# A change to a kernel

A Trainium2 kernel in raw Bass. Each change is traced through the code before it is run; then its result is given, and at the end why.

## The inputs

From the reference program:

~~~python
D_MODEL = 1024
BATCH = 1
SEQ = 256
DEPTH = 1
CHUNK = 64
Q_BLOCK = 128
DSA_HEADS = 8
DSA_HEAD_DIM = D_MODEL // DSA_HEADS
IDX_HEADS = 8
IDX_DIM = 64
IDX_TOPK_MAX = 256
GLA_HEADS = 4
GLA_DK = D_MODEL // 2 // GLA_HEADS
GLA_DV = D_MODEL // GLA_HEADS
GATE_RANK = 16
GATE_TAU = 16.0
N_EXPERTS = 32
TOP_K = 4
D_FF = D_MODEL
SWIGLU_LIMIT = 7.0
SWIGLU_ALPHA = 1.702
EXPERT_BLOCK = 128
EPS = 1e-6
IN_SIZES = (DSA_HEADS * DSA_HEAD_DIM, DSA_HEADS * DSA_HEAD_DIM, DSA_HEADS * DSA_HEAD_DIM,
            IDX_HEADS * IDX_DIM, IDX_DIM, IDX_HEADS,
            GLA_HEADS * GLA_DK, GLA_HEADS * GLA_DK, GLA_HEADS * GLA_DV, GLA_HEADS * GLA_DV,
            GATE_RANK, D_MODEL, D_MODEL)
IN_WIDTH = sum(IN_SIZES)
kernel_name = 'hybrid_dsa_gla_moe_adaln_block'
_drawn_inputs = setup_inputs
def setup_inputs(seed: int = 0) -> dict:
    key = jax.random.key(seed)
    ks = jax.random.split(key, 24)
    D = D_MODEL
    def nrm(k, shape, scale):
        return jax.random.normal(k, shape, jnp.float32) * scale
    return {
        'x': nrm(ks[0], (BATCH, SEQ, D), 1.0),
        'c': nrm(ks[1], (BATCH, D), 1.0),
        'w_ada': nrm(ks[2], (DEPTH, D, 6 * D), D ** -0.5),
        'b_ada': nrm(ks[3], (DEPTH, 6 * D), 0.02),
        'norm1_g': 1.0 + nrm(ks[4], (DEPTH, D), 0.02),
        'w_in': nrm(ks[5], (DEPTH, D, IN_WIDTH), D ** -0.5),
        'w_gate_lr': nrm(ks[6], (DEPTH, GATE_RANK, GLA_HEADS * GLA_DK), GATE_RANK ** -0.5),
        'b_gate': nrm(ks[7], (DEPTH, GLA_HEADS * GLA_DK), 0.1),
        'gla_norm_g': 1.0 + nrm(ks[8], (DEPTH, GLA_DV), 0.02),
        'w_branch_a': nrm(ks[9], (DEPTH, DSA_HEADS * DSA_HEAD_DIM, D), (DSA_HEADS * DSA_HEAD_DIM) ** -0.5),
        'w_branch_b': nrm(ks[10], (DEPTH, GLA_HEADS * GLA_DV, D), (GLA_HEADS * GLA_DV) ** -0.5),
        'w_out': nrm(ks[11], (DEPTH, D, D), D ** -0.5),
        'norm2_g': 1.0 + nrm(ks[12], (DEPTH, D), 0.02),
        'router_w': nrm(ks[13], (DEPTH, D, N_EXPERTS), D ** -0.5),
        'router_b': nrm(ks[14], (DEPTH, N_EXPERTS), 0.01),
        'w_gate_up': nrm(ks[15], (DEPTH, N_EXPERTS, D, 2 * D_FF), D ** -0.5),
        'b_gate_up': nrm(ks[16], (DEPTH, N_EXPERTS, 2 * D_FF), 0.02),
        'w_down': nrm(ks[17], (DEPTH, N_EXPERTS, D_FF, D), D_FF ** -0.5),
        'b_down': nrm(ks[18], (DEPTH, N_EXPERTS, D), 0.02),
        'final_g': 1.0 + nrm(ks[19], (D,), 0.02),
    }
def setup_inputs(seed=0):
    import zlib
    import numpy as np
    out = dict(_drawn_inputs(seed))
    spreads = {}
    factors = {'gla_norm_g': 3.889,
     'b_gate_up': 6.732,
     'b_down': 8.0,
     'final_g': 7.897,
     'router_b': 3.764}
    for name, (base, spread) in spreads.items():
        noise = np.random.default_rng([zlib.crc32(name.encode()), seed]).standard_normal(out[name].shape)
        drawn = base * np.exp(spread * noise) if base else spread * noise
        out[name] = __import__('jax').numpy.asarray(drawn.astype(out[name].dtype))
    for name, factor in factors.items():
        out[name] = (out[name] * factor).astype(out[name].dtype)
    return out
~~~

## The kernel

This version passes the check below. Parts that the changes do not touch are left out, as marked.

~~~python
import itertools
import math
from contextlib import ExitStack
import concourse.bass as bass
from concourse import mybir
F32 = mybir.dt.float32
I32 = mybir.dt.int32
BF16 = mybir.dt.bfloat16
ALU = mybir.AluOpType
ACT = mybir.ActivationFunctionType
AX = mybir.AxisListType
ds = bass.ds
P = 128
CHUNK = 64
EPS = 1e-6
IDX_DIM = 64
GATE_TAU = 16.0
TOP_K = 4
# ... lines 19 to 24 left out
SLOTS = 64
# ... lines 26 to 59 left out
def hybrid_block(nc, x, c, w_ada, b_ada, norm1_g, w_in, w_gate_lr, b_gate, gla_norm_g, w_branch_a, w_branch_b, w_out,
                 norm2_g, router_w, router_b, w_gate_up, b_gate_up, w_down, b_down, final_g, out):
    _, T, D = x.shape
    TT, KT = T // P, D // P
# ... lines 64 to 69 left out
    E = w_gate_up.shape[1]
    MAXB = E + T * TOP_K // SLOTS
# ... lines 72 to 84 left out
    with ExitStack() as ctx:
        KB = 1024
        base = 16512
        def sb(name, at_kb, shape, dt=F32):
            return nc.alloc_sbuf_tensor_at(name, shape, dt, offset=base + int(at_kb * KB))
        def sem(name):
            return ctx.enter_context(nc.semaphore(name))
# ... lines 92 to 112 left out
        h2 = sb("h2", 112, [P, TT, D])
# ... lines 114 to 136 left out
        sh2 = sb("sh2", 176, [P, D])
# ... lines 138 to 146 left out
        ones = sb("ones", 194.5, [P, P])
        before = sb("before", 195, [P, P])
# ... lines 149 to 181 left out
        rs = small("rs", [P, 8])
# ... lines 183 to 188 left out
        chosen = sb("chosen", 189, [P, TT, 3, E])
# ... lines 190 to 195 left out
        first_slot = small("first_slot", [P, TT])
        steps8 = small("steps8", [P, T // SLOTS])
        over = sb("over", 188.25, [P, E, T // SLOTS])
        rpart = sb("rpart", 98, [P, T])
        u0 = sb("u0", 128, [P, D])
# ... lines 201 to 204 left out
        table = small("table", [1, 2 * (MAXB + 1) + 2 * E + 1], I32)
        ends = [0, MAXB + 1, 2 * (MAXB + 1), 2 * (MAXB + 1) + E, 2 * (MAXB + 1) + 2 * E, 2 * (MAXB + 1) + 2 * E + 1]
        table_e, table_w, table_x, table_used, table_n = (table[0:1, a:b] for a, b in zip(ends, ends[1:]))
        sorts_row = small("sorts_row", [P, E])
        sorts_col = small("sorts_col", [3 * E, 1])
        place_of = small("place_of", [3 * E, E])
        key_row = sb("key_row", 187, [P, E])
        ranks = sb("ranks", 188, [P, TT, E])
        dump = sb("dump", 188.75, [3 * E, E])
        over_col = sb("over_col", 187.25, [3 * E, T // SLOTS])
        by_rank = sb("by_rank", 149.25, [E, E])
        blocks_w = sb("blocks_w", 132, [E, 3 * E])
        first_w = sb("first_w", 132.5, [E, P])
        by_place = sb("by_place", 133, [E, E])
        started = sb("started", 133.25, [3 * E, MAXB + 1])
        blocks_col, key_col, rank_col, place_col, place16, first_col, first1, end_col = (
            sb(n, 149.375 + i / 32, [3 * E, 1]) for i, n in enumerate(
                ("blocks_col", "key_col", "rank_col", "place_col", "place16", "first_col", "first1", "end_col")))
        expert_no = small("expert_no", [3 * E, 1])
        of_block = small("of_block", [3 * E, MAXB + 1])
        primer = small("primer", [P, 14])
        iota = small("iota", [P, SLOTS])
        warm = small("warm", [P, 2])
        param_rows = sb("param_rows", 144, [4 * KT + GH, P])
# ... lines 229 to 234 stand in the diff
        zrow = sb("zrow", 148.25, [1, 512], BF16)
        xg = sb("xg", 128, [P, 4, P])
        gx = sb("gx", 130, [P, 512])
        gcl = sb("gcl", 132, [P, 512])
# ... lines 239 to 242 left out
        sel = sb("sel", 144, [P, TT, SLOTS])
        chosen2 = sb("chosen2", 144.5, [P, TT, 2, SLOTS], BF16)
# ... lines 245 to 254 left out
        esel = sb("esel", 148, [3 * E, SLOTS], BF16)
        final = sb("final", 0, [P, TT, D])
        junk2 = sb("junk2", 132, [P, D])
        landing = [sb(f"landing{i}", at, [P, 2, 2048]) for i, at in enumerate((152, 168, 104))]
        fgl = sb("fgl", 152, [P, D])
        bank = [ctx.enter_context(nc.psum_tensor(f"bank{i}", [P, 512], F32)) for i in range(8)]
        sum_bank = [[bank[6], bank[7]], [bank[0], bank[1]]]
        gu_bank = [bank[4], bank[3]]
        x_bank, a_bank = bank[2], bank[5]
        tile_full = sem("tile_full")
        out_act = sem("out_act")
        out_dve = sem("out_dve")
        piece_in = [sem(f"piece_in{i}") for i in range(NP2)]
        x_in, wsm_in, wgl_in, late_in = (sem(n) for n in ("x_in", "wsm_in", "wgl_in", "late_in"))
        param_in, param_full, param_out = (sem(n) for n in ("param_in", "param_full", "param_out"))
        g2_in, fg_in, brow_in = sem("g2_in"), sem("fg_in"), sem("brow_in")
        modq_ready = sem("modq_ready")
        pool_step, dve_step, act_step = sem("pool_step"), sem("dve_step"), sem("act_step")
        consts_ready = sem("consts_ready")
        gain1_ready = sem("gain1_ready")
        csig_ready, silc_ready, xss_ready, xvar_ready, xroot_ready, xn_ready = (
            sem(n) for n in ("csig_ready", "silc_ready", "xss_ready", "xvar_ready", "xroot_ready", "xn_ready"))
        softp_ready, gsum_ready, gexp_ready, gdiff_ready, gdec_ready, kd_ready = (
            sem(n) for n in ("softp_ready", "gsum_ready", "gexp_ready", "gdiff_ready", "gdec_ready", "kd_ready"))
        rel_used, at_masked, s_ready = sem("rel_used"), sem("at_masked"), sem("s_ready")
        nmx_ready, exp_ready, prob_ready, gsig_ready = sem("nmx_ready"), sem("exp_ready"), sem("prob_ready"), sem("gsig_ready")
        oss_ready, ovar_ready, oroot_ready, yb_ready = (sem(n) for n in ("oss_ready", "ovar_ready", "oroot_ready", "yb_ready"))
        merged_ready, x2_ready, x2ss_ready, x2var_ready, x2root_ready, h2_ready = (
            sem(n) for n in ("merged_ready", "x2_ready", "x2ss_ready", "x2var_ready", "x2root_ready", "h2_ready"))
        ranks_ready, places_ready, wt_full, wt_out = (sem(n) for n in ("ranks_ready", "places_ready", "wt_full", "wt_out"))
        rneg_ready, rexp_ready, chosen_ready, wts_ready, tables_ready = (
            sem(n) for n in ("rneg_ready", "rexp_ready", "chosen_ready", "wts_ready", "tables_ready"))
        unit_landed = [sem(f"unit_landed{n}") for n in range(6)]
        gu_in = [sem(f"gu_in{j}") for j in range(8)]
# ... lines 289 to 296 stand in the diff
        part_ready = [sem(f"part{i}_ready") for i in range(3)]
        left_ready, gate_ready, esel_ready, wpart_ready, scaled_act, scaled_dve = (
            sem(n) for n in ("left_ready", "gate_ready", "esel_ready", "wpart_ready", "scaled_act", "scaled_dve"))
        sel_ready, gath_full, gx_out, gxT_full, xg_out = (
            sem(n) for n in ("sel_ready", "gath_full", "gx_out", "gxT_full", "xg_out"))
        selw_ready, selwT_full, selw_out = sem("selw_ready"), sem("selwT_full"), sem("selw_out")
        gu_full, gcl_ready, ucl_ready, sig_ready, gs_ready, act_ready = (
            sem(n) for n in ("gu_full", "gcl_ready", "ucl_ready", "sig_ready", "gs_ready", "act_ready"))
        actT_full, actT_out, y_full, y_out, sc_full = (
            sem(n) for n in ("actT_full", "actT_out", "y_full", "y_out", "sc_full"))
        numbers_ready, zrow_ready = sem("numbers_ready"), sem("zrow_ready")
        ident16_ready, ypart_ready = sem("ident16_ready"), [sem(f"ypart{i}_ready") for i in range(3)]
        yrest_ready = [sem(f"yrest{i}_ready") for i in range(3)]
        iota_ready, add_done, last_full = sem("iota_ready"), sem("add_done"), sem("last_full")
        fss_ready, fvar_ready, froot_ready, rs_ready, stored = (
            sem(n) for n in ("fss_ready", "fvar_ready", "froot_ready", "rs_ready", "stored"))
        def tile(name):
            return bank[5 if name in ("rt", "br") else NUMBER[name] % 8]
# ... lines 315 to 321 left out
        def wait_out(eng, name):
            eng.wait_ge(out_act if TAKER[name] == "A" else out_dve, OUT_COUNT[name])
        class Steps:
            def __init__(self, eng, own):
                self.eng, self.own, self.count, self.last = eng, own, {}, None
            def __call__(self, ins, signal=None):
                signal = signal or self.own
                ins.then_inc(signal, 1)
# ... lines 330 to 335 left out
        def _(sp):
            def load_expert_piece(e, j):
                if j < 8:
                    w = w_gate_up[0, e, (j // 2) * 2 * P:(j // 2 + 1) * 2 * P, :].rearrange("(p r) n -> p r n", r=2)
                    sp.dma_start(gu_slot[j][:], w[:, j % 2, :]).then_inc(gu_in[j], 16)
                else:
                    i = j - 8
                    w = w_down[0, e, (i // 2) * 4 * P:(i // 2 + 1) * 4 * P, :].rearrange("(p r) n -> p r n", r=4)
                    sp.dma_start(dn_slot[i][:], w[:, 2 * (i % 2):2 * (i % 2) + 2, :]).then_inc(dn_in[i], 16)
# ... lines 345 to 350 left out
            for n, (kind, i, last) in enumerate(PIECES):
                if n >= NP2:
                    wait_read(sp, PIECES[n - NP2][2])
                sp.dma_start(piece[n % NP2][:], piece_source(kind, i)).then_inc(piece_in[n % NP2], 16)
                if n == 3:
                    sp.dma_start(wsm[:, :, 0:96], columns(w_in, col["ki"], 96)).then_inc(wsm_in, 16)
                    sp.dma_start(wsm[:, :, 96:P], columns(w_in, col["lr"], 32)).then_inc(wsm_in, 16)
                if n == 4:
                    for i in range(2):
                        sp.dma_start(wgl[64 * i:64 * i + RANK, :], w_gate_lr[0, :, 2 * i * P:2 * (i + 1) * P]).then_inc(wgl_in, 16)
                if n == 7:
                    sp.dma_start(gng[:], gla_norm_g[0:1, :].to_broadcast([P, DV])).then_inc(late_in, 16)
                    sp.dma_start(wr[:], router_w[0].rearrange("(k p) n -> p k n", p=P)).then_inc(late_in, 16)
                    sp.dma_start(rb[:], router_b[0:1, :]).then_inc(late_in, 16)
                if kind in ("wa", "wb") and (kind, i) != ("wb", 1):
                    wait_tile(sp, "o3")
                    load_expert_piece(0, 8 + 2 * (kind == "wb") + i)
            last_users = [[last for n, (_, _, last) in enumerate(PIECES) if n % NP2 == q][-1] for q in range(NP2)]
            for q in (3, 0, 1, 2):
                wait_read(sp, last_users[q])
                load_expert_piece(0, 2 * q)
                load_expert_piece(0, 2 * q + 1)
                if q == 3:
                    wait_tile(sp, "wb3")
                    land(E - 1, 0)
            second_unit_in_place = [gu_in[1], gu_in[3], gu_in[5], gu_in[7], dn_in[1], dn_in[3]]
            wait_tile(sp, "rp1")
# ... lines 378 to 383 stand in the diff
                return sp.value_load(table_x[0:1, place:place + 1] if isinstance(place, int) else table_x[0:1, ds(place, 1)], min_val=0, max_val=E - 1)
            sp.wait_ge(gath_full, 1)
            sp.wait_ge(left_ready, TT)
            land(E - 1, 2)
            for n in range(3, 6):
                sp.wait_ge(second_unit_in_place[n - 3], 32)
                land(E - 1, n)
            sp.wait_ge(tables_ready, 1)
            def land_first_half(place):
                expert = expert_at(sp.snap(place + 1))
                for n in range(3):
                    sp.wait_ge(second_unit_in_place[n + 3], 16 * place + 16)
                    land(expert, n)
                return expert
            with sp.Fori(1, E - 2) as place:
                expert = land_first_half(place)
                for n in range(3, 6):
                    sp.wait_ge(second_unit_in_place[n - 3], 16 * place + 32)
                    land(expert, n)
            expert = expert_at(E - 1)
            for n in range(3):
                sp.wait_ge(second_unit_in_place[n + 3], 16 * (E - 1))
                land(expert, n)
            free = sp.value_load(table_used[0:1, E - 1:E], min_val=1, max_val=MAXB + 1)
            for j in range(6, 12):
# ... lines 409 to 413 left out
                sp.wait_ge(used, free)
                sp.dma_start(place, src).then_inc(there, 16)
            sp.wait_ge(second_unit_in_place[0], 16 * E)
            sp.dma_start(fgl[:], final_g.rearrange("(a n) -> a n", a=1).to_broadcast([P, D])).then_inc(fg_in, 16)
            for t, q in ((0, 0), (1, 0), (1, 1)):
                cols_ = slice(512 * q, 512 * q + 512)
                sp.wait_ge(scaled_dve if t else scaled_act, q + 1)
                sp.dma_start(out[0, t * P:(t + 1) * P, cols_], final[:, t, cols_]).then_inc(stored, 16)
            sp.wait_ge(stored, 32 * TT)
        @block.gpsimd
        def _(pool):
# ... lines 425 to 451 left out
            pool.dma_start(sc2g[:], norm2_g[0:1, :].to_broadcast([P, D])).then_inc(g2_in, 16)
# ... lines 453 to 455 left out
            for n, dst in ((2, gt1), (3, sh2), (4, fgb)):
                pool.dma_start(dst[:], b_ada[0:1, n * D:(n + 1) * D].to_broadcast([P, D])).then_inc(brow_in, 16)
# ... lines 458 to 464 left out
            pool.dma_start(shift_store[:], sh2[0:1, :]).then_inc(shift_out, 16)
            pool.wait_ge(shift_out, 16)
            pool.dma_start(shc[:], shift_store[0].rearrange("(k p) -> p k", p=P), allow_slow_non_contiguous=True).then_inc(shc_in, 16)
# ... lines 468 to 482 left out
            for i in range(3):
                group = sorts_col[E * i:E * (i + 1), :]
                for first, sign in ((-1, 1), (E - 2, -1)):
                    step.settle()
                    step(nc.gpsimd.affine_select(out=group, in_=group, compare_op=ALU.is_ge, fill=0.0, base=first,
                                                 pattern=[[0, 1]], channel_multiplier=sign))
            at = 0
            for first, n, apart in ((6, 5, 6), (3, 5, 6), (4, 5, 6), (7, 5, 6), (5, 5, 6), (2, 5, 6), (0, 2, 1)):
                step.settle()
                step(nc.gpsimd.iota(place_of[:, at:at + n], [[apart, n]], base=first, channel_multiplier=0,
# ... lines 493 to 495 left out
            step(nc.gpsimd.iota(slot_no[:], [[1, SLOTS]], base=1, channel_multiplier=0,
                                allow_small_or_imprecise_dtypes=True), numbers_ready)
            wait_out(pool, "ab7")
            pool.wait_ge(bd_in, 64)
            step.settle()
            step(nc.gpsimd.tensor_tensor(bd[:], bd[:], gt2q[:], ALU.mult), gate_ready)
# ... lines 502 to 511 stand in the diff
            for i in range(2):
                step.settle()
                step(nc.gpsimd.tensor_tensor(wrest[:], wrest[:] if i else wts[:], wparts[:, i, :, :], ALU.subtract))
# ... lines 515 to 524 left out
            copy_units(1, pool.value_load(first_used[0:1, 0:1], min_val=1, max_val=MAXB + 1), 12)
            pool.wait_ge(tables_ready, 1)
            with pool.Fori(2, E - 1) as e:
                copy_units(e, pool.value_load(table_used[0:1, ds(e, 1)], min_val=1, max_val=MAXB + 1), 12)
            copy_units(E - 1, pool.value_load(table_used[0:1, E - 1:E], min_val=1, max_val=MAXB + 1), 6)
        @block.scalar
        def _(act):
# ... lines 532 to 534 left out
            act.dma_start(param_rows[KT:3 * KT, :], b_ada[0, 0:2 * D].rearrange("(k p) -> k p", p=P)).then_inc(param_in, 16)
# ... lines 536 to 595 left out
            step(A(decay[:].rearrange("p h n -> p (h n)"), gsum[:].rearrange("p h n -> p (h n)"), ACT.Exp,
                   scale=1.0 / GATE_TAU), gdec_ready)
# ... lines 598 to 655 left out
            def take_T(dst, kind, i):
                t, half = divmod(i, 2)
                take(f"{kind}{i}", (dst[:, 4 * half:4 * half + 4, t * P:(t + 1) * P],
                                    tile(f"{kind}{i}")[:].rearrange("p (h q) -> p h q", h=4), ACT.Copy, {}))
# ... lines 660 to 670 left out
            def square_sum(t, cc):
                act.wait_ge(x2_ready, 2 * t + cc + 1)
                step.settle()
                step(A(junk[:], x2[t][cc][:], ACT.Square, accum_out=sq[:, 2 * cc + t:2 * cc + t + 1]), x2ss_ready)
            def norm_root(t):
                act.wait_ge(x2var_ready, t + 1)
                step(A(root[:, t:t + 1], sqe[:, t:t + 1], ACT.Sqrt), x2root_ready)
            def take_partial(t):
                take(f"rp{t}", (rpart[:, t * P:(t + 1) * P], tile(f"rp{t}")[:, 0:P], ACT.Copy, {}))
            def round_part(i, t):
                if i:
# ... lines 682 to 688 stand in the diff
            round_part(0, 0)
            square_sum(1, 0)
            round_part(1, 0)
            take_T(h2T, "hh", 2)
            take_T(h2T, "hh", 0)
            square_sum(1, 1)
            take_T(h2T, "hh", 1)
            norm_root(1)
# ... lines 697 to 706 stand in the diff
                step(A(eexp[:, t, :], lg[:, t, 0:E], ACT.Exp, bias=nr8[:, t:t + 1]), rexp_ready)
            round_part(0, 1)
            act.wait_ge(gath_full, 1)
            step(A(gx[:], x_bank[:], ACT.Copy), gx_out)
            act.wait_ge(gxT_full, 1)
            step(A(xg[:].rearrange("p j s -> p (j s)"), x_bank[:], ACT.Copy), xg_out)
            round_part(1, 1)
            act.wait_ge(wt_full, 1)
            A(wT[:], x_bank[:, 0:P], ACT.Copy).then_inc(wt_out, 1)
            act.wait_ge(tables_ready, 1)
            act.wait_ge(part_ready[2], TT)
            nb = act.value_load(table_n, min_val=E, max_val=MAXB)
            def act_block(g1_, g2_):
                act.wait_ge(gu_full, g1_)
                A(sig[:], gu_bank[0][:], ACT.Sigmoid, scale=ALPHA).then_inc(sig_ready, 1)
                if g2_ is not None:
                    act.wait_ge(gath_full, g2_)
                    A(gx[:], x_bank[:], ACT.Copy).then_inc(gx_out, 1)
                act.wait_ge(actT_full, g1_)
                A(actT[:].rearrange("p c s -> p (c s)"), a_bank[:], ACT.Copy).then_inc(actT_out, 1)
                if g2_ is not None:
                    act.wait_ge(gxT_full, g2_)
                    A(xg[:].rearrange("p j s -> p (j s)"), x_bank[:], ACT.Copy).then_inc(xg_out, 1)
# ... lines 730 to 732 left out
                A((selT if g2_ is not None else selwT)[:], gu_bank[0][:, 0:T], ACT.Copy).then_inc(selw_out, 1)
                if g2_ is not None:
                    for i in range(3):
                        act.wait_ge(yrest_ready[i], g1_)
                        A(ypart[i][:], a_bank[:], ACT.Copy).then_inc(ypart_ready[i], 1)
# ... lines 738 to 749 left out
            for q in range(2):
                cols_ = slice(512 * q, 512 * q + 512)
                step(A(final[:, 0, cols_], weighed[:, cols_], ACT.Copy, scale=rs[:, 0:1]), scaled_act)
            act.wait_ge(scaled_act, 2)
            act.dma_start(out[0, 0:P, 512:D], final[:, 0, 512:D]).then_inc(stored, 16)
        @block.vector
        def _(dve):
            V = nc.vector
            step = Steps(dve, dve_step)
            def chain(ins, signal=None):
                step(ins, signal)
                step.settle()
            def inverse_root(n, count, seen, var_ready, root_ready, first=0, done=None):
                c_ = slice(first, first + n)
                dve.wait_ge(*seen)
                chain(V.tensor_scalar(sqe[:, c_], sq[:, c_], 1.0 / count, EPS, ALU.mult, ALU.add), var_ready)
                dve.wait_ge(root_ready, 1 if n > 1 else first + 1)
                chain(V.reciprocal(rt_a[:, c_], root[:, c_]))
                chain(V.tensor_tensor(rt_b[:, c_], rt_a[:, c_], rt_a[:, c_], ALU.mult))
                chain(V.tensor_tensor(rt_b[:, c_], rt_b[:, c_], sqe[:, c_], ALU.mult))
                chain(V.tensor_scalar(rt_b[:, c_], rt_b[:, c_], -0.5, 1.5, ALU.mult, ALU.add))
                chain(V.tensor_tensor(rs[:, c_], rt_a[:, c_], rt_b[:, c_], ALU.mult), done)
# ... lines 772 to 820 left out
            for t in range(TT):
                first = 2 * t * CHUNK + CHUNK
# ... lines 823 to 843 left out
            def state(*numbers):
                for half, n in itertools.product(range(2), numbers):
# ... lines 846 to 849 left out
                    for j in range(2):
# ... lines 851 to 853 left out
                        signal = out_dve if j == 1 else None
# ... lines 855 to 917 left out
            def take_sum(r):
                cols_ = slice(512 * (r % 2), 512 * (r % 2) + 512)
# ... lines 920 to 926 left out
            def take_gate():
                wait_tile(dve, "ab7")
                step(V.tensor_tensor(gt2q[:], tile("ab7")[:], gt2b[:], ALU.add), out_dve)
# ... lines 930 to 934 left out
            def take_wb(i):
# ... lines 936 to 939 left out
                chain(V.tensor_tensor(m, m, tmp[:], ALU.add), merged_ready)
            def take_wo(i):
# ... lines 942 to 945 left out
                chain(V.tensor_tensor(x2[t][cc][:], xv, tmp[:], ALU.add), x2_ready)
                cols_ = slice(512 * cc, 512 * cc + 512)
                step(V.tensor_tensor(h2[:, t, cols_] if t else u0[:, cols_], x2[t][cc][:], sc2g[:, cols_], ALU.mult), u_ready)
# ... lines 949 to 960 stand in the diff
                dve.wait_ge(piece_in[n % NP2], 16 * (n // NP2 + 1))
                if r >= 2:
                    wait_tile(dve, f"ab{r - 2}")
                chain(V.tensor_scalar(dst[:], w[:, 0, :], csig[:, 0:1], None, ALU.mult))
                for k in range(1, KT):
                    chain(V.scalar_tensor_tensor(dst[:], w[:, k, :], csig[:, k:k + 1], dst[:], ALU.mult, ALU.add),
# ... lines 967 to 973 left out
            chain(V.tensor_scalar(bgu[:, D:2 * D], bgu[:, D:2 * D], 1.0, None, ALU.add))
            chain(V.tensor_copy(bias3[:], bgu[:]))
            chain(V.tensor_tensor(bgu[:], bgu[:], bias3[:], ALU.subtract))
# ... lines 977 to 980 left out
            chain(V.tensor_tensor(bgu[2 * E:3 * E, :], bgu[2 * E:3 * E, :], bias3[2 * E:3 * E, :], ALU.subtract))
# ... lines 982 to 1000 left out
            take_wo(2)
            take_gate()
            dve.wait_ge(row_full, 1)
# ... lines 1004 to 1016 stand in the diff
                step(V.memset(primer[:, n:n + 1], 0.0), s_)
            step(V.memset(selT[:], 0.0), selw_out)
            step(V.memset(ypart[2][:], 0.0), ypart_ready[2])
            step(V.memset(zrow[:], 0.0), zrow_ready)
            subtract_part(1, 0)
            dve.wait_ge(numbers_ready, 1)
            step(V.tensor_scalar(esel[:], ones[0:3 * E, 0:SLOTS], expert_no[:], None, ALU.is_gt), esel_ready)
# ... lines 1024 to 1026 left out
            def logits(t):
                wait_tile(dve, f"rl{t}")
                chain(V.scalar_tensor_tensor(lg[:, t, 0:E], tile(f"rl{t}")[:, 0:E], rs[:, t:t + 1], cb[:], ALU.mult, ALU.add), out_dve)
            def four_largest(t):
# ... lines 1031 to 1034 left out
                step(V.tensor_scalar(chosen[:, t, :, :], lgw[:, t:t + 1, 0:E].to_broadcast([P, 3, E]), GONE, None, ALU.is_equal),
                     chosen_ready)
            def router_weights(t):
                dve.wait_ge(rexp_ready, t + 1)
                step.settle()
                chain(V.scalar_tensor_tensor(wts[:, t, :], eexp[:, t, :], 1.0, chosen[:, t, 0, :], ALU.mult, ALU.mult,
                                             accum_out=rt_a[:, t:t + 1]))
                chain(V.reciprocal(rt_b[:, t:t + 1], rt_a[:, t:t + 1]))
                chain(V.tensor_scalar(wts[:, t, :], wts[:, t, :], rt_b[:, t:t + 1], None, ALU.mult))
                step(V.tensor_copy(wts4[:, :, t, :], wts[:, t, :].unsqueeze(1).to_broadcast([P, 2, E])), wts_ready)
            def chosen_of_slots(*slots):
                for t, slot in enumerate(slots):
# ... lines 1047 to 1053 stand in the diff
                step.settle()
                first_slots(t, ranks_)
            logits(0)
            four_largest(0)
            logits(1)
# ... lines 1059 to 1069 stand in the diff
            step(V.tensor_tensor(over[:], counts.unsqueeze(2).to_broadcast([P, E, T // SLOTS]),
                                 steps8[:].unsqueeze(1).to_broadcast([P, E, T // SLOTS]), ALU.is_gt))
            chain(V.tensor_reduce(blocks_col[:], over_col[:], AX.X, ALU.add))
            chain(V.tensor_reduce(blocks[:], over[:], AX.X, ALU.add))
            step(V.tensor_scalar(first_used[:], blocks[0:1, 0:1], 1.0, None, ALU.add), first_count_ready)
            step(V.tensor_copy(ranks[:].rearrange("p t e -> p (t e)"), tile("rt")[:, 0:TT * E]), out_dve)
            step(V.scalar_tensor_tensor(key_col[:], blocks_col[:], sorts_col[:], expert_no[:], ALU.mult, ALU.subtract))
            chain(V.tensor_tensor(key_row[:], blocks[:], sorts_row[:], ALU.mult))
            chain(V.tensor_tensor(key_row[:], key_row[:], iota[:, 0:E], ALU.subtract))
            step(V.tensor_scalar(blocks_w[:], ones[0:E, 0:3 * E], blocks_col[0:E, :], None, ALU.mult))
            chain(V.scalar_tensor_tensor(dump[:], key_row[0:3 * E, :], key_col[:], ones[0:3 * E, 0:E], ALU.is_gt, ALU.mult,
                                         accum_out=rank_col[:]))
            step(V.tensor_scalar(by_rank[:], iota[0:E, 0:E], rank_col[0:E, :], None, ALU.is_equal), ranks_ready)
            chain(V.scalar_tensor_tensor(dump[:], iota[0:3 * E, 0:E], rank_col[:], place_of[:], ALU.is_equal, ALU.mult,
# ... lines 1084 to 1090 stand in the diff
            step(V.tensor_scalar(started[:], iota[0:3 * E, 0:MAXB + 1], first_col[:], None, ALU.is_ge))
            chain(V.tensor_tensor(end_col[:], first_col[:], blocks_col[:], ALU.add))
            step(V.tensor_scalar(first1[:], first_col[:], 1.0, None, ALU.add))
            step(V.tensor_scalar(first_w[:], ones[0:E, :], first_col[0:E, :], None, ALU.mult))
# ... lines 1095 to 1100 stand in the diff
                ins.then_inc(sel_ready, 1)
            def weight_of_slots(one):
# ... lines 1103 to 1108 stand in the diff
                chain(V.scalar_tensor_tensor(slot_id[:, t, :], slot_id[:, t, :], 1.0, chosen[:, t, 0, :], ALU.add, ALU.mult))
            dve.wait_ge(wpart_ready, 1)
            weight_of_slots(wpart[:, 0:1, :])
            dve.wait_ge(gate_ready, 1)
            nb = dve.value_load(table_n, min_val=E, max_val=MAXB)
            def activation(g1_):
                dve.wait_ge(gu_full, g1_)
                V.tensor_scalar(gu_bank[1][:], gu_bank[1][:], LIMIT + 1.0, 1.0 - LIMIT, ALU.min, ALU.max).then_inc(ucl_ready, 1)
                dve.wait_ge(sig_ready, g1_)
                V.scalar_tensor_tensor(gcl[:], gu_bank[0][:], LIMIT, sig[:], ALU.min, ALU.mult).then_inc(gs_ready, 1)
                dve.wait_ge(gs_ready, g1_)
                dve.wait_ge(ucl_ready, g1_)
                V.scalar_tensor_tensor(act_t[:], gcl[:], GATE_MOST, gu_bank[1][:], ALU.min, ALU.mult).then_inc(act_ready, 1)
            def scale_y(into, after, signal):
                dve.wait_ge(y_full, after)
                dve.wait_ge(selw_out, after)
                V.scalar_tensor_tensor(into[:], a_bank[:], slot_w[:], gt2q[:], ALU.mult, ALU.mult).then_inc(signal, 1)
            with dve.Fori(0, dve.snap(nb - 1)) as g:
                g1_ = dve.snap(g + 1)
                e = dve.value_load(table_e[0:1, ds(g + 1, 1)], min_val=0, max_val=E - 1)
                dve.wait_ge(gath_full, g1_)
                dve.wait_ge(selw_ready, g1_)
                V.tensor_scalar(slot_no[:], slot_no[:], float(SLOTS), None, ALU.add).then_inc(iota_ready, 1)
# ... lines 1132 to 1135 left out
                V.tensor_scalar(esel[:], ones[0:3 * E, 0:SLOTS], of_block[:, ds(g + 1, 1)], None, ALU.mult).then_inc(esel_ready, 1)
# ... lines 1137 to 1139 left out
                for i in range(2):
                    dve.wait_ge(ypart_ready[i], dve.snap(g + 2))
                    V.tensor_tensor(a_bank[:], a_bank[:], ypart[i][:], ALU.subtract).then_inc(yrest_ready[i + 1], 1)
# ... lines 1143 to 1145 left out
            for t in range(TT):
                dve.wait_ge(last_full, t + 1)
                for q in range(2):
                    cols_ = slice(512 * q, 512 * q + 512)
# ... lines 1150 to 1152 left out
            for q in range(2):
                cols_ = slice(512 * q, 512 * q + 512)
# ... lines 1155 to 1158 left out
            for q in range(2):
                cols_ = slice(512 * q, 512 * q + 512)
# ... lines 1161 to 1163 left out
        def _(pe):
            M = nc.tensor.matmul
            filled = [0]
            def keep_busy(into, n):
                for _ in range(n):
                    M(into[:], bias3[:, 0:P], bias3[:, 0:512], start=True, stop=True)
            def begin(name):
                assert PLAN[filled[0]][0] == name, (PLAN[filled[0]][0], name)
                if filled[0] >= 8:
                    wait_out(pe, PLAN[filled[0] - 8][0])
                filled[0] += 1
                return tile(name)
# ... lines 1176 to 1218 left out
            nc.tensor.transpose(bank[7][:, 0:4 * KT + GH], param_rows[:], ident[0:4 * KT + GH, 0:4 * KT + GH]).then_inc(param_full, 1)
# ... lines 1220 to 1426 left out
            pe.wait_ge(shc_in, 16)
            ps = begin("hc")
            for k in range(KT):
                M(ps[0:1, 0:E], shc[:, k:k + 1], wr[:, k, :], start=(k == 0), stop=False)
            full(M(ps[0:1, 0:E], ones[0:1, 0:1], rb[:], start=False, stop=True))
            pe.wait_ge(merged_ready, 4)
            for t in range(TT):
                for c in range(2):
                    w = arrived("wo", c)
                    ps = begin(f"wo{2 * c + t}")
# ... lines 1437 to 1439 left out
                if t == 0:
                    add_gate_parts()
                    wait_out(pe, "hc")
                    M(tile("hc")[:, 64:64 + E], ones[0:1, :], rb2[:], start=True, stop=True).then_inc(row_full, 1)
            pe.wait_ge(late_in, 48)
            pe.wait_ge(bias3_ready, 1)
            pe.wait_ge(u_ready, 3)
            transposes("hh2", h2, 1, 0)
# ... lines 1448 to 1453 stand in the diff
                ps = begin(f"rp{t}")
                for r in range(2):
                    wait_out(pe, f"hh{2 * t + r}")
                    for q in range(4):
                        k = 4 * r + q
# ... lines 1459 to 1471 stand in the diff
                                              gx[:].rearrange("p (m i r) -> p m r i", m=2, r=2)[:, j // 2, j % 2, :], ident[:])
# ... lines 1473 to 1498 stand in the diff
            M(ps[:, 2 * E:3 * E], ones[:], chosen[:, 1, 0, :], start=False, stop=True)
            for t in range(TT):
                ins = M(ps[0:3 * E, 3 * E:3 * E + 1], chosen[:, t, :, :].rearrange("p c e -> p (c e)"), ones[:, 0:1],
                        start=(t == 0), stop=(t == TT - 1))
# ... lines 1503 to 1513 stand in the diff
                for (a, b), which, rows in zip(zip(ends, ends[1:]), (expert_no, place16, expert_no, first1, blocks_col),
                                               (of_block, of_block, by_place, by_place, ones)):
                    M(ps[0:1, a:b], which[0:E, :], rows[0:E, 0:b - a], start=True, stop=True)
                full(M(ps[:, 256:256 + E], first_w[:], ident[0:E, 0:E], start=True, stop=True))
            def weight_transposes():
                pe.wait_ge(wts_ready, TT)
                nc.tensor.transpose(x_bank[:, 0:P], wts4[:].rearrange("p q t e -> p (q t e)"), ident[:]).then_inc(wt_full, 1)
# ... lines 1521 to 1536 left out
            def gate_up(landed, g1_, beside={}):
                pe.wait_ge(xg_out, g1_)
                pe.wait_ge(esel_ready, g1_)
                pe.wait_ge(selw_out, g1_)
                for k in range(KT):
                    pe.wait_ge(gu_in[k], landed)
                    for u in range(2):
                        for q in range(2):
                            cols_ = slice(1024 * u + 512 * q, 1024 * u + 512 * q + 512)
                            ins = M(gu_bank[u][64 * q:64 * q + 64, :], xg[:, k % 4, 64 * (k // 4):64 * (k // 4) + 64],
                                    gu_slot[k][:, cols_], start=(k == 0), stop=(k == KT - 1))
                    ins.then_inc(gu_used[k] if k < KT - 1 else gu_full, 1)
                    if k == 0:
                        for u in range(2):
                            for q in range(2):
                                cols_ = slice(1024 * u + 512 * q, 1024 * u + 512 * q + 512)
                                M(gu_bank[u][64 * q:64 * q + 64, :], esel[:], bias3[:, cols_], start=False, stop=False)
                    if k in beside:
                        beside[k]()
            def next_rows(g2_):
# ... lines 1557 to 1564 left out
                ins.then_inc(gath_full, 1)
            def down(landed, g1_, g2_):
# ... lines 1567 to 1572 left out
                for t in range(TT):
                    M(gu_bank[0][:, t * P:(t + 1) * P], chosen2[:, t, :, :].rearrange("p a s -> p (a s)"), ident16[:], start=True, stop=True)
                for t in range(TT):
                    ins = M(gu_bank[0][:, T:T + 3], chosen2[:, t, :, :].rearrange("p a s -> p (a s)"), wtcol[:, 3 * t:3 * t + 3],
# ... lines 1577 to 1582 left out
                if g2_ is not None:
                    pe.wait_ge(gx_out, g2_)
                    gather_transposes(x_bank)
                scatter(1).then_inc(sc_full, 1)
                pe.wait_ge(actT_out, g1_)
                for f in range(KT):
                    if f % 2 == 0:
                        pe.wait_ge(dn_in[f // 2], landed)
                    for q in range(2):
                        ins = M(a_bank[64 * q:64 * q + 64, :], actT[:, f % 4, 64 * (f // 4):64 * (f // 4) + 64],
# ... lines 1593 to 1601 stand in the diff
                pe.wait_ge(part_ready[i], TT)
            wait_out(pe, "te")
            wait_out(pe, "rt")
            pe.wait_ge(wt_out, 1)
            pe.wait_ge(gate_ready, 1)
            with pe.Fori(0, pe.snap(nb - 1)) as g:
# ... lines 1608 to 1613 left out
                gate_up(landed_next, g2_)
# ... lines 1615 to 1635 left out
~~~

## The check

Each version is built for the chip and then run in the instruction-level simulator with its race detector on. The run must end, and the outputs must be finite and agree with the reference within bounds. A version can fail by a data race, a semaphore race, a deadlock, NaN or inf, wrong values, a read of memory that it has not written, or a refusal by the build. The simulator fills memory that was never written with NaN and refuses most reads of bytes that still belong to an earlier tile.

## Change 1, to the kernel above

~~~diff
--- before.py
+++ after.py
@@ -229,6 +229,7 @@
         gt2q = sb("gt2q", 149.75, [P, 512])
         pick = sb("pick", 151.75, [P, TT, SLOTS], BF16)
         part = [sb(f"part{i}", at, [P, TT, D], BF16) for i, at in enumerate((120, 124, 190))]
+        rows1 = sb("rows1", 132, [P, D])
         left = [sb("left0", 132, [P, D]), sb("left1", 138, [P, D])]
         slot_no = sb("slot_no", 146.5, [P, SLOTS])
         weighed = sb("weighed", 140, [P, D])
@@ -289,8 +290,8 @@
         dn_in = [sem(f"dn_in{j}") for j in range(4)]
         bgu_in, bd_in = sem("bgu_in"), sem("bd_in")
         first_count_ready = sem("first_count_ready")
-        u_ready, row_full, row_out, rank0_full, rank1_full, sel0_ready, shift_out, shc_in, rs1_ready, scaled_ready, added_ready = (
-            sem(n) for n in ("u_ready", "row_full", "row_out", "rank0_full", "rank1_full", "sel0_ready", "shift_out", "shc_in", "rs1_ready", "scaled_ready", "added_ready"))
+        u_ready, row_full, row_out, rank0_full, rank1_full, sel0_ready, shift_out, shc_in, added_ready = (
+            sem(n) for n in ("u_ready", "row_full", "row_out", "rank0_full", "rank1_full", "sel0_ready", "shift_out", "shc_in", "added_ready"))
         gu_used = [sem(f"gu_used{j}") for j in range(8)]
         dn_used = [sem(f"dn_used{j}") for j in range(3)]
         bias3_ready = sem("bias3_ready")
@@ -378,6 +379,7 @@
             load_expert_piece(0, 11)
             sp.wait_ge(h2_ready, 2)
             sp.wait_ge(added_ready, 2)
+            sp.wait_ge(gath_full, 1)
             sp.wait_ge(gate_ready, 1)
             land(E - 1, 1)
             def expert_at(place):
@@ -502,10 +504,6 @@
             wait_tile(pool, "wo3")
             for i in range(2):
                 step(nc.gpsimd.memset(ypart[i][:], 0.0), ypart_ready[i])
-            for half in range(2):
-                cols_ = slice(512 * half, 512 * half + 512)
-                pool.wait_ge(scaled_ready, half + 1)
-                nc.gpsimd.tensor_tensor(h2[:, 1, cols_], h2[:, 1, cols_], sh2[:, cols_], ALU.add).then_inc(added_ready, 1)
             pool.wait_ge(wts_ready, TT)
             wparts = wpart[:].rearrange("p e (t i) -> p i t e", i=3)
             step(nc.gpsimd.tensor_copy(wparts[:, 0, :, :], wts[:]))
@@ -682,7 +680,7 @@
                     act.wait_ge(left_ready, t + 1)
                 else:
                     act.wait_ge(added_ready if t else h2_ready, 2)
-                step(A(part[i][:, t, :], left[t][:] if i else h2[:, t, :], ACT.Copy), part_ready[i])
+                step(A(part[i][:, t, :], left[t][:] if i else rows1[:] if t else h2[:, 0, :], ACT.Copy), part_ready[i])
             square_sum(0, 0)
             square_sum(0, 1)
             norm_root(0)
@@ -697,10 +695,6 @@
             take_T(h2T, "hh", 3)
             take_partial(0)
             take_partial(1)
-            act.wait_ge(rs1_ready, 1)
-            for half in range(2):
-                cols_ = slice(512 * half, 512 * half + 512)
-                A(h2[:, 1, cols_], h2[:, 1, cols_], ACT.Copy, scale=rs[:, 1:2]).then_inc(scaled_ready, 1)
             step(A(warm[:, 1:2], ident[:, 0:1], ACT.Exp))
             for t in range(TT):
                 act.wait_ge(rneg_ready, t + 1)
@@ -949,12 +943,11 @@
             def norm_scale(t):
                 dve.wait_ge(x2ss_ready, 2 * t + 2)
                 chain(V.tensor_tensor(sq[:, t:t + 1], sq[:, t:t + 1], sq[:, TT + t:TT + t + 1], ALU.add))
-                inverse_root(1, D, (x2ss_ready, 2 * t + 2), x2var_ready, x2root_ready, first=t,
-                             done=rs1_ready if t else None)
-            def first_rows():
+                inverse_root(1, D, (x2ss_ready, 2 * t + 2), x2var_ready, x2root_ready, first=t)
+            def normed_rows(t, into, raw, signal):
                 for half in range(2):
                     cols_ = slice(512 * half, 512 * half + 512)
-                    step(V.scalar_tensor_tensor(h2[:, 0, cols_], u0[:, cols_], rs[:, 0:1], sh2[:, cols_], ALU.mult, ALU.add), h2_ready)
+                    step(V.scalar_tensor_tensor(into[:, cols_], raw[:, cols_], rs[:, t:t + 1], sh2[:, cols_], ALU.mult, ALU.add), signal)
             def weigh(r):
                 n = PIECE_NO["ada", 4 + r]
                 w, dst = piece[n % NP2], modq[r % 2]
@@ -1004,13 +997,13 @@
             step(V.tensor_copy(cb[:], tile("hc")[:, 64:64 + E]), row_out)
             step.settle()
             norm_scale(0)
-            first_rows()
+            normed_rows(0, h2[:, 0, :], u0, h2_ready)
             def subtract_part(i, t):
                 dve.wait_ge(part_ready[i], t + 1)
                 if i:
                     step(V.tensor_tensor(part[2][:, t, :], left[t][:], part[1][:, t, :], ALU.subtract), part_ready[2])
                 else:
-                    chain(V.tensor_tensor(left[t][:], h2[:, t, :], part[0][:, t, :], ALU.subtract), left_ready)
+                    chain(V.tensor_tensor(left[t][:], rows1[:] if t else h2[:, 0, :], part[0][:, t, :], ALU.subtract), left_ready)
             take_wo(1)
             subtract_part(0, 0)
             for n, s_ in enumerate(gu_used + dn_used + [y_full]):
@@ -1047,7 +1040,7 @@
                     V.tensor_scalar(chosen2[:, t, :, :], slot_no[:].unsqueeze(1).to_broadcast([P, 2, SLOTS]), slot, None, ALU.is_equal)
             def first_slots(t, ranks_):
                 chain(V.scalar_tensor_tensor(first_slot[:, t:t + 1], ranks_, 1.0, chosen[:, t, 0, 0:1], ALU.add, ALU.mult))
-                V.tensor_scalar(sel[:, t, :], slot_no[:], first_slot[:, t:t + 1], None, ALU.is_equal).then_inc(
+                V.tensor_scalar(sel[:, t, :], slot_no[:], first_slot[:, t:t + 1], rs[:, t:t + 1], ALU.is_equal, ALU.mult).then_inc(
                     sel_ready if t else sel0_ready, 1)
             def choose_slots(t, rank_full, ranks_):
                 dve.wait_ge(rank_full, 1)
@@ -1059,11 +1052,7 @@
             choose_slots(0, rank0_full, bank[4][:, 0:1])
             four_largest(1)
             choose_slots(1, rank1_full, bank[3][:, 0:1])
-            router_weights(0)
-            router_weights(1)
-            chosen_of_slots(first_slot[:, 0:1], first_slot[:, 1:2])
-            dve.wait_ge(added_ready, 2)
-            subtract_part(0, 1)
+            normed_rows(1, rows1, h2[:, 1, :], added_ready)
             wait_tile(dve, "rt")
             counts, counts_col = tile("rt")[:, TT * E:TT * E + E], tile("rt")[0:3 * E, (TT + 1) * E:(TT + 1) * E + 1]
             chain(V.tensor_tensor(over_col[:], counts_col.to_broadcast([3 * E, T // SLOTS]), steps8[0:3 * E, :], ALU.is_gt))
@@ -1084,7 +1073,7 @@
                                          accum_out=place_col[:]))
             step(V.tensor_scalar(by_place[:], iota[0:E, 0:E], place_col[0:E, :], None, ALU.is_equal))
             chain(V.tensor_scalar(place16[:], place_col[:], 16.0, 16.0, ALU.mult, ALU.add))
-            subtract_part(1, 1)
+            subtract_part(0, 1)
             wait_tile(dve, "br")
             chain(V.scalar_tensor_tensor(dump[:], place_of[:], place_col[:], tile("br")[0:3 * E, 4 * E:5 * E], ALU.is_lt, ALU.mult,
                                          accum_out=first_col[:]), out_dve)
@@ -1095,6 +1084,9 @@
             step.settle()
             step(V.scalar_tensor_tensor(of_block[:], iota[0:3 * E, 0:MAXB + 1], end_col[:], started[:], ALU.is_lt, ALU.mult),
                  places_ready)
+            router_weights(0)
+            router_weights(1)
+            chosen_of_slots(first_slot[:, 0:1], first_slot[:, 1:2])
             def select(e):
                 for t in range(TT):
                     ins = V.tensor_scalar(pick[:, t, :], slot_no[:], slot_id[:, t, ds(e, 1)], None, ALU.is_equal)
@@ -1103,6 +1095,7 @@
                 V.tensor_copy(wtcol[:], one.rearrange("p a b -> p (a b)")).then_inc(selw_ready, 1)
             wait_tile(dve, "te")
             chain(V.tensor_copy(table[:], tile("te")[0:1, 0:ends[5]]), tables_ready)
+            subtract_part(1, 1)
             for t in range(TT):
                 chain(V.scalar_tensor_tensor(slot_id[:, t, :], tile("te")[:, 256:256 + E], float(SLOTS), ranks[:, t, :],
                                              ALU.mult, ALU.add), out_dve if t == 1 else None)
@@ -1448,6 +1441,8 @@
             pe.wait_ge(row_out, 1)
             transposes("hh0", u0, None, 0)
             transposes("hh1", u0, None, 1)
+            wait_out(pe, "wo2")
+            keep_busy(bank[7], 4)
             pe.wait_ge(u_ready, 4)
             transposes("hh3", h2, 1, 1)
             for t in range(TT):
@@ -1459,13 +1454,18 @@
                         ins = M(ps[32 * q:32 * q + 32, 0:P], wr[:, k, :], h2T[:, k, t * P:(t + 1) * P], start=(r == 0), stop=(r == 1))
                 full(ins)
                 ps = begin(f"rl{t}")
+                keep_busy(ps, 2)
                 wait_out(pe, f"rp{t}")
                 full(M(ps[:, 0:E], rpart[:, t * P:(t + 1) * P], stack[:], start=True, stop=True))
             def gather(into, t):
                 for q in range(2):
-                    ins = M(into[64 * q:64 * q + 64, :], sel[:, t, :], h2[:, t, 512 * q:512 * q + 512],
+                    cols_ = slice(512 * q, 512 * q + 512)
+                    ins = M(into[64 * q:64 * q + 64, :], sel[:, t, :], h2[:, 1, cols_] if t else u0[:, cols_],
                             start=(t == 0), stop=(t == TT - 1))
                 return ins
+            def shift_rows(into):
+                for q in range(2):
+                    M(into[64 * q:64 * q + 64, :], ones[0:1, 0:SLOTS], sh2[0:1, 512 * q:512 * q + 512], start=False, stop=False)
             def gather_transposes(into):
                 for j in range(4):
                     ins = nc.tensor.transpose(into[:, j * P:(j + 1) * P],
@@ -1473,26 +1473,19 @@
                 ins.then_inc(gxT_full, 1)
             def zero_sums(t, q):
                 M(sum_bank[t][q][:], zrow[0:1, 0:P], zrow[:], start=True, stop=False)
-            pe.wait_ge(zrow_ready, 1)
-            zero_sums(0, 0)
-            zero_sums(0, 1)
-            zero_sums(1, 1)
             pe.wait_ge(chosen_ready, 1)
             M(bank[4][:, 0:E], before[:], chosen[:, 0, 0, :], start=True, stop=True).then_inc(rank0_full, 1)
-            wait_out(pe, "rl0")
-            zero_sums(1, 0)
             M(bank[3][:, 0:E], ones[:], chosen[:, 0, 0, :], start=True, stop=False)
+            ps = begin("rt")
+            wait_out(pe, "hh1")
+            M(ps[:, 0:E], before[:], chosen[:, 0, 0, :], start=True, stop=True)
+            M(ps[:, E:3 * E], ones[:], chosen[:, 0, 0:2, :], start=True, stop=False)
             wait_out(pe, "rl1")
-            pe.wait_ge(h2_ready, 2)
             pe.wait_ge(sel0_ready, 1)
             gather(x_bank, 0)
             pe.wait_ge(chosen_ready, 2)
             M(bank[3][:, 0:E], before[:], chosen[:, 1, 0, :], start=False, stop=True).then_inc(rank1_full, 1)
-            ps = begin("rt")
-            wait_out(pe, "hh1")
-            M(ps[:, 0:E], before[:], chosen[:, 0, 0, :], start=True, stop=True)
-            M(ps[:, E:3 * E], ones[:], chosen[:, 0, 0:2, :], start=True, stop=False)
-            pe.wait_ge(added_ready, 2)
+            shift_rows(x_bank)
             pe.wait_ge(sel_ready, 1)
             gather(x_bank, 1).then_inc(gath_full, 1)
             M(ps[:, E:2 * E], before[:], chosen[:, 1, 0, :], start=False, stop=False)
@@ -1503,11 +1496,14 @@
             full(ins)
             pe.wait_ge(gx_out, 1)
             gather_transposes(x_bank)
+            pe.wait_ge(zrow_ready, 1)
+            for t in range(TT):
+                for q in range(2):
+                    zero_sums(t, q)
             def rank_blocks():
                 ps = begin("br")
                 pe.wait_ge(ranks_ready, 1)
                 full(M(ps[0:3 * E, 4 * E:5 * E], blocks_w[:], by_rank[:], start=True, stop=True))
-                weight_transposes()
             def block_tables():
                 ps = begin("te")
                 pe.wait_ge(places_ready, 1)
@@ -1593,9 +1589,8 @@
                                 dn_slot[f // 2][:, f % 2, 512 * q:512 * q + 512], start=(f == 0), stop=(f == KT - 1))
                     if f % 2 == 1:
                         ins.then_inc(dn_used[f // 2] if f < KT - 1 else y_full, 1)
-            keep_busy(gu_bank[0], 3)
             pe.wait_ge(ident16_ready, 1)
-            gate_up(16, 1, {0: rank_blocks, 2: block_tables})
+            gate_up(16, 1, {0: rank_blocks, 2: block_tables, 4: weight_transposes})
             pe.wait_ge(tables_ready, 1)
             nb = pe.value_load(table_n, min_val=E, max_val=MAXB)
             for i in range(3):
~~~

### Trace

1. Hunks in order.
 - Allocations: `rows1 = sb("rows1", 132, [P, D])`, 4096 bytes a partition, so 132 to 136 KB.
 - Semaphores: `rs1_ready` and `scaled_ready` go; `added_ready` stays.
 - SP: adds `sp.wait_ge(gath_full, 1)` before `land(E - 1, 1)`.
 - Pool: the two adds of `sh2` into `h2[:, 1]` go, with their `scaled_ready` waits.
 - ScalarE: `round_part(0, 1)` reads `rows1`; the scaling of `h2[:, 1]` goes.
 - VectorE: `normed_rows(1, rows1, h2[:, 1, :], added_ready)`; `sel` is multiplied by `rs`; the router weights, `chosen_of_slots` and both t=1 `subtract_part` calls move later.
 - TensorE: extra `keep_busy`; `gather` reads raw `u0` and `h2[:, 1]`; new `shift_rows`; the `zero_sums` and `rt` starts move; `weight_transposes` moves to k=4.

2. Gather arithmetic. Formerly the gathered row was u·rs + sh2. Now `sel` holds rs in place of 1, and `shift_rows` adds `ones` × `sh2` once per slot to both column halves of `x_bank`. For a used slot this gives u·rs + sh2, the same value. An empty slot receives sh2 instead of 0, which is finite. The order is `gather(x_bank, 0)` with start=True, `shift_rows` with start=False, and `gather(x_bank, 1)` with stop; all three write the same 64-row halves, so accumulation holds.

3. Does SP overwrite what the gather still reads? `landing[1]` spans 168 to 184 KB and covers `sh2` at 176. `land(E - 1, 1)` waits `added_ready` 2 (the VectorE reads of `sh2`) and now `gath_full` 1, which follows `shift_rows`. `landing[2]`, 104 to 120, covers `h2`. `land(E - 1, 2)` waits `gath_full` and `left_ready` TT. Both are closed.

4. `u0` at 128 to 132 overlaps `xg` (128) and `gx` (130). ScalarE writes `gx` only after `gath_full` 1, behind the gather of `u0`, and `xg` only after `gxT_full`. The longer life of `u0` is covered.

5. Removed waits. `rs1_ready` and `scaled_ready` disappear from both sides. PE no longer waits `added_ready` or `h2_ready` before the gather; `sel0_ready` and `sel_ready` are raised by VectorE instructions that read `rs`. `u_ready` 4 was awaited before `hh3`, which covers `h2[:, 1]`. `added_ready` still reaches 2, from two VectorE halves.

6. Is there a cycle? VectorE reaches `subtract_part(0, 1)`, which needs `part_ready[0]` 2. ScalarE supplies it after `added_ready` 2, raised earlier by VectorE. ScalarE `round_part(1, 1)` waits `left_ready` 2, given by that subtraction. PE `rank_blocks` waits `ranks_ready`, given earlier. `block_tables` waits `places_ready`, given after `br`. `weight_transposes` at k=4 waits `wts_ready` 2, which VectorE raises right after `places_ready`. `subtract_part(1, 1)` after `tables_ready` waits `part_ready[1]` 2, which ScalarE gives before it waits for `wt_full`. No cycle appears.

7. `weight_transposes` writes `x_bank` at k=4. `gate_up` waits `xg_out` 1 first, so ScalarE has finished reading the bank. `keep_busy(ps, 2)` writes a bank that `begin` just claimed. `keep_busy(bank[7], 4)` follows `wait_out(pe, "wo2")`; the plan that maps names to banks is left out, so no finding rests on it.

8. Bytes of `rows1`. The old occupant is `left0`, also at 132. `subtract_part(1, 0)` waits `part_ready[1]` 1, so ScalarE has finished with `left0`, and VectorE's own last read of it comes many settled instructions before `normed_rows(1, ...)`. The beginning of `rows1`'s life is therefore clear. What of its end?

9. Other names in 132 to 136 KB: `blocks_w = sb("blocks_w", 132, [E, 3 * E])`, `first_w` at 132.5, `by_place` at 133, `started` at 133.25, and `gcl` at 132. With E = 32, `blocks_w` takes 96 × 4 = 384 bytes on partitions 0 to 31, exactly `rows1[0:32, 0:96]`. `by_place` takes 128 bytes at 133, which is `rows1[0:32, 256:288]`.

10. Order on VectorE: `normed_rows(1, rows1, ...)`; `wait_tile(dve, "rt")`; the counts; `step(V.tensor_scalar(blocks_w[:], ...))`; ranks; `by_place`; `place16`; only then `subtract_part(0, 1)`. That call holds `dve.wait_ge(part_ready[0], 2)`, and it reads `rows1[:]`. So `blocks_w` and `by_place` are written while `rows1` still has two readers.

11. Reader one is ScalarE: `A(part[0][:, 1, :], rows1[:], ACT.Copy)` after `added_ready` 2. Does anything make VectorE's write of `blocks_w` wait for it? The only cross-engine wait between is `rt`. PE completes `rt` after `rank1_full`, `sel_ready`, `gath_full` and the count matmuls, all fed by VectorE; `pe.wait_ge(gx_out, 1)`, the first wait there on later ScalarE work, stands after `full(ins)`. The `part_ready[0]` wait is after the write. Thus the ScalarE read and the VectorE write of the same SBUF bytes are unordered. The Trainium skill's architecture overview says engines run in parallel unless a semaphore stands between them, and calls unsynced access to the same memory a hazard.

12. In the older order `subtract_part(0, 1)` preceded the `rt` work and its t=1 source was `h2[:, 1]` at 112 to 120, outside 132 to 136, so these small tables did not collide with it. The move and the new address together create the fault.

13. Reader two is VectorE itself. On every schedule `left[1] = rows1 - part[0]` sees block counts in `rows1[0:32, 0:96]` and 0/1 flags in columns 256 to 287. The three bf16 parts then sum to the damaged rows, so tokens 128 to 159 feed wrong inputs to later experts. This would be wrong values if the run survived.

14. Weighing. The missing order exists on every run of this code and is met when `blocks_w` is written against ScalarE's read, ahead of any output comparison. ScalarE may in practice finish its copy before that write, in which case only the damaged values would show; but no semaphore expresses that order, so the race detector should report it. The forecast is a data race on SBUF at 132 KB between `rows1` and `blocks_w`, with wrong values as the second possibility.

Verdict before the run: it fails with a data race (chance of passing: 4 in 100).

### Result

The version read memory that it had not written, or went out of bounds.

~~~text
RuntimeError: Attempt to read data for sbuf tensor rows1_217 (id: 174) accessed memory that's potentially conflicting with
  - blocks_w_194 (line 89, 
~~~

## Trying a fix

Steps 9 and 10 of the trace found this fault: `blocks_w` is written at 132 KB before `rows1` has been read for the last time. The message names those two tensors; it is cut after `line 89`. A repair must give the rows bytes that no small table takes.

~~~diff
--- before.py
+++ after.py
@@ -230,6 +230,6 @@
         pick = sb("pick", 151.75, [P, TT, SLOTS], BF16)
         part = [sb(f"part{i}", at, [P, TT, D], BF16) for i, at in enumerate((120, 124, 190))]
-        rows1 = sb("rows1", 132, [P, D])
         left = [sb("left0", 132, [P, D]), sb("left1", 138, [P, D])]
+        rows1 = left[1]
         slot_no = sb("slot_no", 146.5, [P, SLOTS])
         weighed = sb("weighed", 140, [P, D])
~~~

The rows now live at 138 to 142 KB, clear of every printed table. `subtract_part(0, 1)` works in place after `part_ready[0]` reaches 2, so ScalarE has read the rows by then, and one tensor name avoids an ownership conflict. No space is added. The new risk is an occupant at 138 declared in a left-out line, since the first write there comes without the old `added_ready` wait, or a second fault in the reordered matmuls. Passing is likelier than not. Chance of passing: 77 in 100.

The patched version passed the check.

The run confirms that the new place and the in-place subtraction are accepted; no chip ran it. The patch cures the fault, with no added wait, and keeps the change's order. It gives up a separate copy of the rows, which nothing reads after the subtraction. "A repair must give the rows bytes that no small table takes" is too strong: `subtract_part(0, 1)` before `blocks_w` would also end the overlap. The doubt about 138 KB rested on left-out lines.

## Why change 1 failed

The deciding rule is the check's own: most reads of bytes that another tensor has since taken are refused, and the read of `rows1` here was. The `subtract_part(0, 1)` read is late on every schedule; the ScalarE copy could be late too, since no wait orders it. Before the change the same call came ahead of the `rt` work and read `h2[:, 1]`, at 116 to 120 KB. By the code a chip would also be harmed: `left[1]` would take block counts for row values (not run).

The trace in hindsight. Steps 9, 10 and 13 reached the real bytes and order. Step 12 gave 112 to 120 KB for `h2[:, 1]`; that is all of `h2`, and the t=1 half is 116 to 120, which is outside 132 to 136 all the same. Step 9 leaves `junk2` out of its list, which is also printed at 132 KB; the outcome does not turn on it. Step 14 went wrong: "so the race detector should report it". It ranked an unordered pair above the VectorE read, although step 13 had placed that fault "On every schedule".

Step 13 filed it as "wrong values if the run survived", without testing it against the stated check, which "refuses most reads of bytes that still belong to an earlier tile". The names `rows1` and `blocks_w` are separate allocations, and program order alone put the VectorE read behind the other tensor's write.

The ScalarE race of step 11 follows from the printed waits but was not reported as a race. The cut message does not say which engine's read was refused. The patched version does not have it: the small tables no longer share bytes with the rows, and the in-place write of `left[1]` waits for `part_ready[0]` 2, which follows ScalarE's copy.

To carry over. When a change gives a buffer an address shared with other tensors, or moves one of its readers later, list every write to those bytes between its write and its last read. Most reads that come after another tensor's write there are refused by this check, before any comparison of values; put every reader before that write, with a wait between (on one engine an explicit drain serves too), or give the buffer bytes that no other tensor takes while it is in use.
